# Reordering the hand-offs between engines around the output projection and the first feed-forward tiles: start of the mixer low parts, PSUM bank order, down-projection preparation, Strassen operand sums

A Trainium2 kernel in raw Bass, reviewed for correctness before it was run.

## The reference

~~~python
import jax, jax.numpy as jnp
from jax import lax
import numpy as np
D_MODEL = 1024
BATCH = 1
SEQ = 1024
DEPTH = 1
HEAD_DIM = 64
N_Q_HEADS = D_MODEL // HEAD_DIM
N_KV_HEADS = N_Q_HEADS // 4
GQA_GROUP = N_Q_HEADS // N_KV_HEADS
ATTN_WIDTH = N_Q_HEADS * HEAD_DIM
KV_WIDTH = N_KV_HEADS * HEAD_DIM
WINDOW = 128
BLOCK = 128
CONV_WIDTH = D_MODEL
CONV_K = 3
D_FF = -(-8 * D_MODEL // (3 * 256)) * 256
SPLIT_SIZES = (ATTN_WIDTH, KV_WIDTH, KV_WIDTH, CONV_WIDTH, CONV_WIDTH, CONV_WIDTH, D_MODEL, D_MODEL)
IN_WIDTH = sum(SPLIT_SIZES)
SPLIT_POINTS = np.cumsum(SPLIT_SIZES)[:-1].tolist()
ALPHA = (2.0 * DEPTH) ** 0.25
BETA = (8.0 * DEPTH) ** -0.25
LN_EPS = 1e-5
NEG_INF = -1e30
kernel_name = "hybrid_shortconv_swa_sink_alibi_deepnorm"
def layer_norm(x, g, b):
    xf = x.astype(jnp.float32)
    mu = jnp.mean(xf, axis=-1, keepdims=True)
    var = jnp.mean(jnp.square(xf - mu), axis=-1, keepdims=True)
    y = (xf - mu) * lax.rsqrt(var + LN_EPS) * g.astype(jnp.float32) + b.astype(jnp.float32)
    return y.astype(x.dtype)
def alibi_slopes(n_heads):
    return np.array([2.0 ** (-8.0 * (i + 1) / n_heads) for i in range(n_heads)], dtype=np.float32)
def short_conv_mixer(b_gate, c_gate, h, conv_w):
    u = c_gate * h
    rhs = conv_w[:, None, :].astype(u.dtype)
    y = lax.conv_general_dilated(u, rhs, window_strides=(1,), padding=[(CONV_K - 1, 0)],
                                 dimension_numbers=('NWC', 'WIO', 'NWC'),
                                 feature_group_count=CONV_WIDTH)
    return b_gate * y
def sliding_window_attention(q, k, v, sinks):
    bsz, seq = q.shape[0], q.shape[1]
    nblk = seq // BLOCK
    qb = q.reshape(bsz, nblk, BLOCK, N_KV_HEADS, GQA_GROUP, HEAD_DIM)
    def band(t):
        tb = t.reshape(bsz, nblk, BLOCK, N_KV_HEADS, HEAD_DIM)
        prev = jnp.pad(tb[:, :-1], ((0, 0), (1, 0), (0, 0), (0, 0), (0, 0)))
        return jnp.concatenate([prev, tb], axis=2)
    kb, vb = band(k), band(v)
    scores = jnp.einsum('bnqkgd,bnskd->bnkgqs', qb, kb).astype(jnp.float32) * (HEAD_DIM ** -0.5)
    qi = np.arange(BLOCK)[:, None]
    kj = np.arange(2 * BLOCK)[None, :]
    dist = BLOCK + qi - kj
    in_window = (dist >= 0) & (dist < WINDOW)
    key_pos = (np.arange(nblk)[:, None] - 1) * BLOCK + np.arange(2 * BLOCK)[None, :]
    valid = in_window[None] & (key_pos >= 0)[:, None, :]
    slopes = alibi_slopes(N_Q_HEADS).reshape(N_KV_HEADS, GQA_GROUP)
    bias = -slopes[:, :, None, None] * np.abs(dist).astype(np.float32)[None, None]
    scores = jnp.where(valid[None, :, None, None], scores + bias, NEG_INF)
    sink = sinks.astype(jnp.float32).reshape(N_KV_HEADS, GQA_GROUP)[:, :, None, None]
    m = jnp.maximum(jnp.max(scores, axis=-1, keepdims=True), sink)
    p = jnp.exp(scores - m)
    probs = p / (jnp.sum(p, axis=-1, keepdims=True) + jnp.exp(sink - m))
    out = jnp.einsum('bnkgqs,bnskd->bnqkgd', probs.astype(v.dtype), vb)
    return out.reshape(bsz, seq, ATTN_WIDTH)
def setup_inputs(seed: int = 0) -> dict:
    key = jax.random.key(seed)
    ks = jax.random.split(key, 13)
    f32 = jnp.float32
    x = jax.random.normal(ks[0], (BATCH, SEQ, D_MODEL), f32)
    w_in = jax.random.normal(ks[1], (DEPTH, D_MODEL, IN_WIDTH), f32) * D_MODEL ** -0.5
    conv_w = jax.random.normal(ks[2], (DEPTH, CONV_K, CONV_WIDTH), f32) * CONV_K ** -0.5
    attn_sinks = jax.random.normal(ks[3], (DEPTH, N_Q_HEADS), f32) * 0.5
    w_out = jax.random.normal(ks[4], (DEPTH, D_MODEL, D_MODEL), f32) * (D_MODEL ** -0.5 * BETA)
    ln1_g = 1.0 + 0.02 * jax.random.normal(ks[5], (DEPTH, D_MODEL), f32)
    ln1_b = 0.02 * jax.random.normal(ks[6], (DEPTH, D_MODEL), f32)
    w_gate = jax.random.normal(ks[7], (DEPTH, D_MODEL, D_FF), f32) * D_MODEL ** -0.5
    w_up = jax.random.normal(ks[8], (DEPTH, D_MODEL, D_FF), f32) * D_MODEL ** -0.5
    w_down = jax.random.normal(ks[9], (DEPTH, D_FF, D_MODEL), f32) * (D_FF ** -0.5 * BETA)
    ln2_g = 1.0 + 0.02 * jax.random.normal(ks[10], (DEPTH, D_MODEL), f32)
    ln2_b = 0.02 * jax.random.normal(ks[11], (DEPTH, D_MODEL), f32)
    return {"x": x, "w_in": w_in, "conv_w": conv_w, "attn_sinks": attn_sinks, "w_out": w_out,
            "ln1_g": ln1_g, "ln1_b": ln1_b, "w_gate": w_gate, "w_up": w_up, "w_down": w_down,
            "ln2_g": ln2_g, "ln2_b": ln2_b}
def reference(x, w_in, conv_w, attn_sinks, w_out, ln1_g, ln1_b, w_gate, w_up, w_down, ln2_g, ln2_b):
    bsz, seq = x.shape[0], x.shape[1]
    for l in range(DEPTH):
        proj = jnp.einsum('bsd,de->bse', x, w_in[l])
        q, k, v, cb, cc, ch, g_conv, g_attn = jnp.split(proj, SPLIT_POINTS, axis=-1)
        y_conv = short_conv_mixer(cb, cc, ch, conv_w[l])
        y_attn = sliding_window_attention(q, k, v, attn_sinks[l])
        merged = jax.nn.sigmoid(g_conv) * y_conv + jax.nn.sigmoid(g_attn) * y_attn
        mix = jnp.einsum('bse,ed->bsd', merged, w_out[l])
        x = layer_norm(ALPHA * x + mix, ln1_g[l], ln1_b[l])
        hid = jax.nn.silu(jnp.einsum('bsd,df->bsf', x, w_gate[l])) * jnp.einsum('bsd,df->bsf', x, w_up[l])
        ffn = jnp.einsum('bsf,fd->bsd', hid, w_down[l])
        x = layer_norm(ALPHA * x + ffn, ln2_g[l], ln2_b[l])
    return x.reshape(bsz, seq, D_MODEL)
_drawn_inputs = setup_inputs
def setup_inputs(seed=0):
    import zlib
    import numpy as np
    out = dict(_drawn_inputs(seed))
    spreads = {}
    factors = {'attn_sinks': 7.906, 'ln2_g': 2.923, 'ln2_b': 2.83}
    for name, (base, spread) in spreads.items():
        noise = np.random.default_rng([zlib.crc32(name.encode()), seed]).standard_normal(out[name].shape)
        drawn = base * np.exp(spread * noise) if base else spread * noise
        out[name] = __import__('jax').numpy.asarray(drawn.astype(out[name].dtype))
    for name, factor in factors.items():
        out[name] = (out[name] * factor).astype(out[name].dtype)
    return out
~~~

## The kernel before

This version passed the check below.

Parts that the change does not touch are left out, as marked.

~~~python
from contextlib import ExitStack
import numpy as np
import concourse.bass as bass
from concourse import mybir
F32 = mybir.dt.float32
F32R = mybir.dt.float32r
ALU = mybir.AluOpType
ACT = mybir.ActivationFunctionType
AX_X = mybir.AxisListType.X
P = 128
D = 1024
S = 1024
DT = D // P
HALF = 512
HD = 64
NQ, NKV = 16, 4
G = NQ // NKV
NB = S // P
DFF = 2816
FT = DFF // P
NG = FT // 2
ALPHA = 2.0 ** 0.25
EPS = 1e-5
NEG = -1e30
SCALE = HD ** -0.5
COL_Q, COL_K, COL_V = 0, D, D + NKV * HD
COL_CB = COL_V + NKV * HD
COL_CC, COL_CH, COL_GC, COL_GA = (COL_CB + D * n for n in (1, 2, 3, 4))
PRO_TILES = 4
TILES = [("q", 0), ("q", 1), ("ga", 0), ("ga", 1)] + [(x, j) for j in (0, 1) for x in ("cc", "ch", "gc", "cb")]
PRO_UNITS = [(0, 0), (1, 0), (0, 1), (1, 1), (2, 0), (2, 1), (3, 0), (3, 1)]
NT = len(TILES)
IN_TILES = PRO_TILES + NKV * NT
OUT_TILES = 2 * DT
COLS = {"q": COL_Q, "ga": COL_GA, "cc": COL_CC, "ch": COL_CH, "cb": COL_CB, "gc": COL_GC}
# ... lines 36 to 48 left out
STEPS = head_schedule()
WARM = [26, 4, 4, 4, 0]
PAIRS = 2 * (NG - 1)
FIRST_HIGH, SECOND_SUM, SECOND_LOW, THIRD_DIFF, FIRST_LOW, FIRST_SUM, FOURTH_DIFF = range(7)
U2, U3, UP0, GATE0, HID0, LOW0, UP1, PART1, SUM1, GATE1, HID1, LOW1 = range(1, 13)
STEPS_OF = 12
SOFT = 8
def turned(n, kb):
    return 0 if n == 0 else 2 * n - 1 + kb
NTURN = 2 * NB - 1
def build(nc, x, w_in, conv_w, sinks, w_out, ln1_g, ln1_b, w_gate, w_up, w_down, ln2_g, ln2_b, out):
    ctx = ExitStack()
    with ctx:
        def sem(name):
            return ctx.enter_context(nc.semaphore(name))
        def sb(stack, name, shape, dt=F32):
            return stack.enter_context(nc.sbuf_tensor(name, shape, dt))
# ... lines 66 to 149 left out
        ps = ctx.enter_context(nc.psum_tensor("ps", [P, 8, HALF], F32))
        SCORE, TURN, OUT = 3, 5, 7
# ... lines 152 to 236 left out
        BX, BY, BZ, BW = 0, 1, 2, 3
        def out_slot(v):
            return 4 + v % 2 if v in (10, 11, 14, 15) else 2 + v % 2
        def out_slot_free(v):
            return v - 1 if v < 10 else DT if v < 12 else v - 3
        def out_hi(v):
            hi = ffn_hi(out_slot(v))
            return hi if v not in (10, 11, 14, 15) else hi.rearrange("p (t c) -> p t c", c=P)
        def out_lo(v):
            lo = ffn_lo(out_slot(v))
            return lo if v not in (10, 11, 14, 15) else lo.rearrange("p (t c) -> p t c", c=P)
        OB = 4
        MEAN, VAR, INV = 6, 7, 5
        ROW_BANKS = [4, 6, 0, 2, 4, 6, 0, 2]
        def row_out(i):
            return rows[:, i % 4]
        def row_banks(i):
            return ps[:, ROW_BANKS[i]:ROW_BANKS[i] + 2, :]
        def ln2_row(n):
            return raw[:, n].rearrange("p t c -> p (t c)")
        @block.sync
        def _(sp):
# ... lines 259 to 274 left out
            with sp.Fori(0, NKV) as k:
                for i, (kind, j) in enumerate(TILES):
                    sp.wait_ge(w_lo_s, k * NT + (PRO_TILES + i - 1))
                    load_w(i % 2, w_in, k * (2 * P) + (COLS[kind] + P * j))
            def load_ffn(s):
# ... lines 280 to 339 left out
        def _(pool):
# ... lines 341 to 377 left out
            def channel_sum(q, m):
# ... lines 379 to 385 left out
                else:
                    pool.wait_ge(acc_s, 7 * q + m - 1)
                pool.tensor_tensor(acc[:], first, res[:, m, half(q)], ALU.add).then_inc(acc_s, 1)
            def even_squares(q):
                for m in (2, 4, 6):
# ... lines 391 to 394 left out
            def out_low_part(v):
                pool.wait_ge(w_hi_s, IN_TILES + v + 1)
                pool.tensor_tensor(out_lo(v), raw[:, v % 2], fp(out_hi(v)), ALU.subtract).then_inc(w_lo_s, 1)
            for v in range(DT):
                out_low_part(v + 2)
# ... lines 400 to 405 left out
            ffn_low_part(0)
            for v in range(3):
                channel_sum(1, v)
            out_low_part(14)
            channel_sum(1, 3)
            out_low_part(15)
            channel_sum(1, 4)
            ffn_low_part(1)
            channel_sum(1, 5)
            ffn_low_part(2)
            channel_sum(1, 6)
            channel_sum(1, 7)
            ffn_low_part(3)
            even_squares(1)
            def down_low_part(i, c, t):
                pool.wait_ge(wd_hi_s, i * 4 + (c + t + 1))
                pool.tensor_tensor(wd_lo[:, t], raw_d[:], fp(wd_hi[:, t]), ALU.subtract).then_inc(wd_lo_s, 1)
            def pair_weights(i, c):
                def landed(which):
                    pool.wait_ge(blk_in[which], i * 64 + 16 * (c + 1))
                def summed(n):
                    pool.wait_ge(sum_s, i * 16 + (4 * c + n))
                def low(j):
# ... lines 429 to 433 left out
                    pool.tensor_tensor(wide(ring(w_lo, n)), src, fp(wide(ring(w_hi, n))),
                                       ALU.subtract).then_inc(pl_s, 1)
                landed(A21)
                landed(A22)
                pool.tensor_tensor(w_sum[:, 0], wide(block_raw(A21)), wide(block_raw(A22)), ALU.add).then_inc(sum_s, 1)
                landed(A11)
                summed(1)
                pool.tensor_tensor(w_sum[:, 1], w_sum[:, 0], wide(block_raw(A11)), ALU.subtract).then_inc(sum_s, 1)
                low(FIRST_HIGH)
                low(SECOND_SUM)
                low(SECOND_LOW)
                pool.tensor_tensor(wide(block_raw(A21)), wide(block_raw(A11)), wide(block_raw(A21)),
                                   ALU.subtract).then_inc(sum_s, 1)
                low(THIRD_DIFF)
                low(FIRST_LOW)
                pool.wait_ge(pl_s, i * 28 + (7 * c + 2))
                pool.tensor_tensor(w_sum[:, 1], wide(block_raw(A12)), w_sum[:, 1], ALU.subtract).then_inc(sum_s, 1)
                low(FIRST_SUM)
                low(FOURTH_DIFF)
            down_low_part(0, 0, 0)
            for t in range(4):
                pool.wait_ge(dhi_s, t + 1)
                pool.tensor_tensor(a3_lo[:, t], w_sum[:, t % 2], fp(a3_hi[:, t]), ALU.subtract).then_inc(dlo_s, 1)
            down_low_part(0, 0, 1)
            for t in range(4):
                pool.wait_ge(last_hi_s, t + 1)
                pool.tensor_tensor(act_lo[:, t, half(1)], fourth[:, t * HALF:(t + 1) * HALF],
                                   fp(act_hi[:, t, half(1)]), ALU.subtract).then_inc(last_lo_s, 1)
            with pool.Fori(0, (NG - 2) // 2) as i:
                for c in range(4):
                    pair_weights(i, c)
                    down_low_part(i, 2 * (c // 2) + 2, c % 2)
                    pool.wait_ge(pl_s, i * 28 + (7 * c + 7))
            for c in range(4):
                pair_weights((NG - 2) // 2, c)
                down_low_part((NG - 2) // 2, 2 * (c // 2) + 2, c % 2)
                pool.wait_ge(pl_s, (NG - 2) // 2 * 28 + (7 * c + 7))
            pool.wait_ge(rows_in, 32)
# ... lines 472 to 475 left out
        def _(act):
            def high_part(landed, slot, free, count):
                act.wait_ge(w_in_s[slot], landed)
                if free is not None:
                    act.wait_ge(free, count)
                act.activation(w_hi[:, slot], raw[:, slot], ACT.Copy).then_inc(w_hi_s, 1)
            def x_high(i):
                act.wait_ge(x_turned, i + 1)
                st, cg = i // 2, i % 2
                act.activation(act_hi[:, 4 * cg:4 * cg + 4, blk(st)],
                               ps[:, 4 + i % 4, :].rearrange("p (c s) -> p c s", c=4), ACT.Copy).then_inc(x_hi_s, 1)
            for i in range(16):
                x_high(i)
# ... lines 489 to 509 left out
            with act.Fori(0, NKV) as k:
# ... lines 511 to 516 left out
                for step, n in STEPS:
# ... lines 518 to 549 left out
                    elif step == "turn":
                        for kb in range(1 if n == 0 else 0, 2):
                            i = k * NTURN + (turned(n, kb) + 1)
                            act.wait_ge(turn_s, i)
                            act.activation(pt_hi[:, kb], ps[:, TURN + kb, :], ACT.Copy).then_inc(pt_hi_s, 1)
                    else:
                        act.wait_ge(values_s, k * NB + (n + 1))
                        if n:
                            act.wait_ge(o_s, k * (3 * NB) + 3 * n)
                        act.activation(o_lo[:], ps[HD:P, OUT, :], ACT.Copy).then_inc(olo_s, 1)
                act.wait_ge(merge_s, k * 2 + 1)
            def mixer_high(h, m):
                act.activation(m_hi[h][:, m], res[:, m, half(h)], ACT.Copy, scale=0.5).then_inc(m_hi_s, 1)
            act.wait_ge(merge_s, 2 * NKV - 1)
            for m in range(DT):
                mixer_high(0, m)
            high_part(16 * ((IN_TILES + 1) // 2 + 1), 1, unit_s, 2 * IN_TILES)
            act.wait_ge(merge_s, 2 * NKV)
            for m in range(4):
                mixer_high(1, m)
            def ffn_high_part(s, free, count):
                act.wait_ge(fw_in[s], 16)
                act.wait_ge(free, count)
                act.activation(ffn_hi(s), ffn_raw(s), ACT.Copy).then_inc(fw_hi_s, 1)
            def squares(q, ms=range(DT)):
                for m in ms:
# ... lines 576 to 578 left out
                    dst = sq_acc[:, m] if m < 2 else sq[:, m % 2]
                    act.activation(dst, res[:, m, half(q)], ACT.Square).then_inc(sq_s, 1)
            def root(q):
                act.wait_ge(stat_s, 3 * q + 2)
                act.activation(std[:], ps[:, VAR, 0:4], ACT.Sqrt, bias=eps[:]).then_inc(std_s, 1)
            def norm_high(q, ms):
                for m in ms:
                    act.wait_ge(norm_s, 8 * q + m + 1)
                    act.activation(act_hi[:, m, half(q)], res[:, m, half(q)], ACT.Identity,
                                   bias=lnb[:, m:m + 1]).then_inc(n_hi_s, 1)
            def out_high_part(v):
                act.wait_ge(w_in_s[v % 2], 16 * ((IN_TILES + v) // 2 + 1))
                act.wait_ge(out_s, out_slot_free(v))
                act.activation(out_hi(v), raw[:, v % 2], ACT.Copy).then_inc(w_hi_s, 1)
            act.wait_ge(params_in, 16 * 6)
            out_high_part(2)
# ... lines 595 to 610 left out
            ffn_high_part(3, out_s, 14)
            def silu(h, t):
                act.wait_ge(f_s, 4 * h + 2 * t + 1)
                if h:
                    act.wait_ge(hid_s, 3 * t + 1)
                act.activation(t_g[:, t], ps[:, 2 * t, :], ACT.Tanh, scale=0.5).then_inc(silu_s, 1)
                act.wait_ge(hid_s, 6 * h + 3 * t + 2)
                act.activation(hid_hi[:, t, half(h)], u_st[:, t], ACT.Copy, scale=0.5).then_inc(silu_s, 1)
            squares(1)
            silu(0, 0)
            root(1)
            norm_high(1, range(DT))
            silu(0, 1)
            def down_high_part(i, c, t):
                act.wait_ge(wd_in, i * 64 + 16 * (c + t + 1))
                act.activation(wd_hi[:, t], raw_d[:], ACT.Copy).then_inc(wd_hi_s, 1)
            for t in range(4):
                act.wait_ge(asum_s, 3 * t + 1)
                act.activation(a1_hi[:, t], u3[:], ACT.Copy).then_inc(ahi_s, 1)
                act.wait_ge(asum_s, 3 * t + 2)
                act.activation(a2_hi[:, t], w_sum[:, 0], ACT.Copy).then_inc(ahi_s, 1)
            act.wait_ge(out_s, OUT_TILES)
            down_high_part(0, 0, 0)
            silu(1, 0)
            for t in range(4):
                act.wait_ge(diff_s, t + 1)
                act.activation(a3_hi[:, t], w_sum[:, t % 2], ACT.Copy).then_inc(dhi_s, 1)
            down_high_part(0, 0, 1)
            act.wait_ge(f_s, 8)
            for t in range(4):
                act.wait_ge(asum_s, 3 * t + 3)
                act.activation(act_hi[:, t, half(1)], fourth[:, t * HALF:(t + 1) * HALF], ACT.Copy).then_inc(last_hi_s, 1)
            silu(1, 1)
            def product_high(i, c, j):
                n = 7 * c + j
                landed = {FIRST_HIGH: A11, SECOND_LOW: A22, FIRST_LOW: A12}
                if j in landed:
                    act.wait_ge(blk_in[landed[j]], i * 64 + 16 * (c + 1))
                else:
                    act.wait_ge(sum_s, i * 16 + (4 * c + {SECOND_SUM: 2, THIRD_DIFF: 3, FIRST_SUM: 1, FOURTH_DIFF: 4}[j]))
                if n >= 4:
                    act.wait_ge(prod_s, i * 28 + (n - 3))
                src = left(j)
                if j in (FIRST_HIGH, SECOND_LOW, THIRD_DIFF, FIRST_LOW):
                    src = wide(src)
                act.activation(wide(ring(w_hi, n)), src, ACT.Copy).then_inc(ph_s, 1)
            def first_copy(i, c):
                act.wait_ge(prod_s, i * 28 + (7 * c + 1))
                act.wait_ge(pair_s, i * 48 + (STEPS_OF * c + HID0))
                act.activation(u_st[:, 0], ps[:, BX, :], ACT.Copy).then_inc(s1_s, 1)
            def gate_tanh(i, c, h):
                if h == 0:
                    act.wait_ge(prod_s, i * 28 + (7 * c + FIRST_LOW + 1))
                    act.wait_ge(pair_s, i * 48 + (STEPS_OF * c + LOW0))
                    act.activation(t_g[:, 0], ps[:, BX, :], ACT.Tanh, scale=0.5).then_inc(tanh_s, 1)
                else:
                    act.wait_ge(pair_s, i * 48 + (STEPS_OF * (c + 1) + SUM1))
                    act.activation(t_g[:, 1], u_st[:, 1], ACT.Tanh, scale=0.5).then_inc(tanh_s, 1)
            def hidden_high(i, c, h):
                act.wait_ge(pair_s, i * 48 + (STEPS_OF * (c + 1) + (HID0, HID1)[h]))
                act.wait_ge(d_s, i * 32 + 16 * (c // 2 + 1))
                act.activation(hid_hi[:, c % 2, half(h)], t_g[:, h], ACT.Copy, scale=0.5).then_inc(hh_s, 1)
# ... lines 673 to 710 left out
            def row_scale(i):
                act.wait_ge(inv2_s, i + 1)
                act.wait_ge(rgam_s, i + 1)
                act.activation(row_out(i), row_out(i), ACT.Copy, scale=inv2[:, i % 2:i % 2 + 1]).then_inc(rscl_s, 1)
            def row_act(i):
                if i:
# ... lines 717 to 721 left out
        def _(dve):
            dve.wait_ge(tables, 13)
            for i in range(16):
# ... lines 725 to 727 left out
                dve.tensor_tensor(act_lo[dst], ps[:, 4 + i % 4, :].rearrange("p (c s) -> p c s", c=4),
                                  fp(act_hi[dst]), ALU.subtract).then_inc(x_lo_s, 1)
            for i in range(4):
                j, h = PRO_UNITS[i]
                dve.wait_ge(v_turned, i + 1)
                src = ps[:, 3 + i % 2, :].rearrange("p (b e d) -> p e b d", b=4, e=2)
                for e in range(2):
                    dst = res[:, 2 * (2 * j + e) + 1, 4 * HD * h:4 * HD * (h + 1)].rearrange("p (b d) -> p b d", b=4)
                    dve.tensor_copy(dst, src[:, e]).then_inc(v_kept, 1)
            dve.wait_ge(params_in, 16 * 6)
            with dve.Fori(0, NKV) as k:
                def prep_done(n):
                    dve.wait_ge(prep_dve, k * 9 + n)
                dve.wait_ge(prep_act, k * 2 + 1)
                dve.tensor_tensor(ks_lo[:], res[:, bass.ds(k * 2, 1), :].rearrange("p a s -> p (a s)"),
                                  fp(ks_hi[:]), ALU.subtract).then_inc(prep_dve, 1)
                dve.wait_ge(prep_act, k * 2 + 2)
                dve.tensor_tensor(vs[:, :, HD:2 * HD],
                                  res[:, bass.ds(k * 2 + 1, 1), 0:NB * HD].rearrange("p a (b d) -> p (a b) d", b=NB),
                                  fp(vs[:, :, 0:HD]), ALU.subtract).then_inc(prep_dve, 1)
                for g in range(G):
                    dve.scalar_tensor_tensor(out=bias[:, g], in0=negdist[:], scalar=slope[:, g:g + 1], in1=mask[:],
                                             op0=ALU.mult, op1=ALU.add).then_inc(prep_dve, 1)
                prep_done(6)
                dve.tensor_scalar(slope[:], slope[:], 2.0 ** (-8.0 * G / NQ), None, ALU.mult).then_inc(prep_dve, 1)
                dve.tensor_copy(snkc[:], snk[:, bass.ds(k * G, G)]).then_inc(prep_dve, 1)
                dve.tensor_copy(cwc[:], cw[:, bass.ds(k * 2, 2), :]).then_inc(prep_dve, 1)
# ... lines 755 to 797 left out
                def softmax(n):
# ... lines 799 to 808 left out
                    dve.tensor_scalar(neg_m[:], mx[:], -1.0, None, ALU.mult).then_inc(soft_s, 1)
                    dve.tensor_tensor(sink_d[:], snkc[:], mx[:], ALU.subtract).then_inc(soft_s, 1)
                def normalise(n):
                    lo = P if n == 0 else 0
# ... lines 813 to 817 left out
                    dve.tensor_tensor(prob[:, :, lo:], prob[:, :, lo:],
                                      rden[:].rearrange("p (g o) -> p g o", o=1).broadcast_to([P, G, 2 * P - lo]),
                                      ALU.mult).then_inc(soft_s, 1)
                def gate_attention(n):
                    def o_done(i):
# ... lines 823 to 827 left out
                    lo = o_lo[:].rearrange("p (j e q) -> p e j q", j=2, e=2)
                    for e in range(2):
                        dve.tensor_tensor(o_sum[e * HD:(e + 1) * HD], o_ps[:, e], lo[:, e], ALU.add).then_inc(o_s, 1)
                    o_done(2)
                    dve.wait_ge(ga_s, k * 4 + 4)
                    dve.scalar_tensor_tensor(out=tga[:, :, blk(n)], in0=tga[:, :, blk(n)], scalar=1.0,
                                             in1=o_sum[:], op0=ALU.add, op1=ALU.mult).then_inc(o_s, 1)
                for step, n in STEPS:
                    if step == "unit":
                        unit(n)
                    elif step == "scores":
                        softmax(n)
                        normalise(n)
                    elif step == "turn":
                        for kb in range(1 if n == 0 else 0, 2):
                            dve.wait_ge(pt_hi_s, k * NTURN + (turned(n, kb) + 1))
                            dve.tensor_tensor(pt_lo[:, kb], ps[:, TURN + kb, :], fp(pt_hi[:, kb]),
                                              ALU.subtract).then_inc(pt_lo_s, 1)
                    else:
                        gate_attention(n)
                soft_done(NB - 1, SOFT)
                conv_done(1, 12)
                dve.wait_ge(o_s, k * (3 * NB) + 3 * NB)
            def mixer_low(h, m):
                dve.wait_ge(m_hi_s, DT * h + m + 1)
                dve.scalar_tensor_tensor(out=m_lo[h][:, m], in0=res[:, m, half(h)], scalar=0.5,
                                         in1=fp(m_hi[h][:, m]), op0=ALU.mult, op1=ALU.subtract).then_inc(m_lo_s, 1)
            def x_sum(h, m):
                dve.wait_ge(m_lo_s, DT * h + m + 1)
                dve.tensor_tensor(res[:, m, half(h)], fp(act_hi[:, m, half(h)]), fp(act_lo[:, m, half(h)]),
                                  ALU.add).then_inc(xsum_s, 1)
            def centre(q):
                def odd_squares(m):
                    dve.wait_ge(sq_s, 8 * q + m + 1)
                    if m > 3:
                        dve.wait_ge(odd_s, 3 * q + m // 2 - 1)
                    dve.tensor_tensor(sq_acc[:, 1], sq_acc[:, 1], sq[:, 1], ALU.add).then_inc(odd_s, 1)
                dve.wait_ge(stat_s, 3 * q + 1)
                for m in range(DT):
                    tile = res[:, m, half(q)]
                    dve.tensor_tensor(tile, tile, ps[:, MEAN, :], ALU.subtract).then_inc(cen_s, 1)
                    if m == 5:
                        odd_squares(3)
                odd_squares(5)
                odd_squares(7)
            def invert(q):
                dve.wait_ge(std_s, q + 1)
                dve.reciprocal(inv[:], std[:]).then_inc(inv_s, 1)
            def norm_low(q, m):
                dve.wait_ge(n_hi_s, 8 * q + m + 1)
                dve.scalar_tensor_tensor(out=act_lo[:, m, half(q)], in0=res[:, m, half(q)], scalar=lnb[:, m:m + 1],
                                         in1=fp(act_hi[:, m, half(q)]), op0=ALU.add,
                                         op1=ALU.subtract).then_inc(n_lo_s, 1)
            def normalise_half(q, ms):
                dve.wait_ge(stat_s, 3 * q + 3)
                dve.wait_ge(sq_s, 8 * q + 8)
                for m in ms:
                    tile = res[:, m, half(q)]
                    dve.scalar_tensor_tensor(out=tile, in0=tile, scalar=lng[:, m:m + 1], in1=ps[:, INV, :],
                                             op0=ALU.mult, op1=ALU.mult).then_inc(norm_s, 1)
                    if m > ms[0]:
                        norm_low(q, m - 1)
                norm_low(q, ms[-1])
            dve.memset(inv[:], 0.0).then_inc(res_s, OB)
            for m in range(DT):
                mixer_low(0, m)
            for v in range(OUT_TILES):
                h, m = v // DT, v % DT
                if h == 0:
                    x_sum(0, m)
                dve.wait_ge(out_s, v + 1)
                dve.wait_ge(xsum_s, DT * 2 if h else 2 * m + 1)
                dve.scalar_tensor_tensor(out=res[:, m, half(h)], in0=res[:, m, half(h)], scalar=ALPHA,
                                         in1=ps[:, v % OB, :], op0=ALU.mult, op1=ALU.add).then_inc(res_s, 1)
                if h == 0:
                    mixer_low(1, m)
                    x_sum(1, m)
                if v == DT + 1:
                    dve.wait_ge(res_s, OB + DT)
                    centre(0)
                if v == DT + 3:
                    invert(0)
                if v in (DT + 4, DT + 5):
                    normalise_half(0, range(4 * (v - DT - 4), 4 * (v - DT - 3)))
            def hidden(h, t):
                dve.wait_ge(silu_s, 4 * h + 2 * t + 1)
                if h:
                    dve.wait_ge(hid_s, 3 * t + 3)
                dve.scalar_tensor_tensor(out=u_st[:, t], in0=t_g[:, t], scalar=1.0, in1=ps[:, 2 * t, :],
                                         op0=ALU.add, op1=ALU.mult).then_inc(hid_s, 1)
                dve.wait_ge(f_s, 4 * h + 2 * t + 2)
                dve.wait_ge(hid_s, 6 * h + 3 * t + 1)
                dve.tensor_tensor(u_st[:, t], u_st[:, t], ps[:, 2 * t + 1, :], ALU.mult).then_inc(hid_s, 1)
                dve.wait_ge(silu_s, 4 * h + 2 * t + 2)
                dve.scalar_tensor_tensor(out=hid_lo[:, t, half(h)], in0=u_st[:, t], scalar=0.5,
                                         in1=fp(hid_hi[:, t, half(h)]), op0=ALU.mult,
                                         op1=ALU.subtract).then_inc(hid_s, 1)
            def token_sums(t):
                if t:
                    dve.wait_ge(alo_s, 2 * t)
                dve.tensor_tensor(u3[:], res[:, t, half(1)], res[:, t, half(0)], ALU.subtract).then_inc(asum_s, 1)
                dve.wait_ge(asum_s, 3 * t + 1)
                dve.scalar_tensor_tensor(out=w_sum[:, 0], in0=res[:, 4 + t, half(1)], scalar=lnb[:, 4 + t:5 + t],
                                         in1=u3[:], op0=ALU.add, op1=ALU.subtract).then_inc(asum_s, 1)
                dve.wait_ge(asum_s, 3 * t + 2)
                if t == 0:
                    dve.wait_ge(fw_lo_s, 4)
                dve.scalar_tensor_tensor(out=fourth[:, t * HALF:(t + 1) * HALF], in0=res[:, 4 + t, half(0)],
                                         scalar=lnb[:, 4 + t:5 + t], in1=w_sum[:, 0], op0=ALU.add,
                                         op1=ALU.subtract).then_inc(asum_s, 1)
                dve.wait_ge(ahi_s, 2 * t + 1)
                dve.tensor_tensor(a1_lo[:, t], u3[:], fp(a1_hi[:, t]), ALU.subtract).then_inc(alo_s, 1)
                dve.wait_ge(ahi_s, 2 * t + 2)
                dve.tensor_tensor(a2_lo[:, t], w_sum[:, 0], fp(a2_hi[:, t]), ALU.subtract).then_inc(alo_s, 1)
            def depth_difference(t):
                if t == 0:
                    dve.wait_ge(f_s, 6)
                    dve.wait_ge(alo_s, 8)
                    dve.wait_ge(ab_s, 2)
                if t >= 2:
                    dve.wait_ge(dlo_s, t - 1)
                dve.scalar_tensor_tensor(out=w_sum[:, t % 2], in0=res[:, 4 + t, half(1)], scalar=b_diff[:, t:t + 1],
                                         in1=res[:, t, half(1)], op0=ALU.add, op1=ALU.subtract).then_inc(diff_s, 1)
            dve.tensor_scalar(alpha_b[:], lnb[:], ALPHA, None, ALU.mult).then_inc(ab_s, 1)
            dve.tensor_tensor(b_diff[:], lnb[:, 4:8], lnb[:, 0:4], ALU.subtract).then_inc(ab_s, 1)
            dve.wait_ge(res_s, OB + OUT_TILES)
            centre(1)
            hidden(0, 0)
            invert(1)
            normalise_half(1, range(DT))
            hidden(0, 1)
            dve.wait_ge(norm_s, 2 * DT)
            for t in range(4):
                token_sums(t)
            hidden(1, 0)
            for t in range(4):
                depth_difference(t)
            hidden(1, 1)
            dve.wait_ge(diff_s, 4)
            dve.wait_ge(asum_s, 12)
            dve.memset(inv[:], 0.0).then_inc(pair_s, STEPS_OF)
            def add_down(i, c, v, how):
                h, m = v // DT, v % DT
                tile = res[:, m, half(h)]
                dve.wait_ge(d_s, i * 32 + (16 * c + v + 1))
                if how == "first":
                    dve.scalar_tensor_tensor(out=tile, in0=tile, scalar=ALPHA, in1=ps[:, 4 + v % 4, :], op0=ALU.mult,
                                             op1=ALU.add).then_inc(add_s, 1)
                elif how == "biased":
                    dve.scalar_tensor_tensor(out=tile, in0=tile, scalar=alpha_b[:, m:m + 1], in1=ps[:, 4 + v % 4, :],
                                             op0=ALU.add, op1=ALU.add).then_inc(add_s, 1)
                else:
                    dve.tensor_tensor(tile, tile, ps[:, 4 + v % 4, :], ALU.add).then_inc(add_s, 1)
            for v in range(2 * DT):
                add_down(0, 0, v, "first")
            def pair(i, c, down=None):
                def product_done(j):
                    dve.wait_ge(prod_s, i * 28 + (7 * c + j + 1))
                def done(step):
                    dve.wait_ge(pair_s, i * 48 + (STEPS_OF * (c + 1) + step))
                def low(h):
                    dve.wait_ge(hh_s, i * 8 + (2 * c + h + 1))
                    dve.scalar_tensor_tensor(out=hid_lo[:, c % 2, half(h)], in0=t_g[:, h], scalar=0.5,
                                             in1=fp(hid_hi[:, c % 2, half(h)]), op0=ALU.mult,
                                             op1=ALU.subtract).then_inc(pair_s, 1)
                u1, u2 = u_st[:, 0], u_st[:, 1]
                x, y, z, w = (ps[:, b, :] for b in (BX, BY, BZ, BW))
                product_done(SECOND_SUM)
                dve.wait_ge(s1_s, i * 4 + (c + 1))
                dve.tensor_tensor(u2, u1, y, ALU.add).then_inc(pair_s, 1)
                product_done(THIRD_DIFF)
                dve.tensor_tensor(u3[:], u1, y, ALU.add).then_inc(pair_s, 1)
                done(U3)
                dve.tensor_tensor(u1, u3[:], w, ALU.add).then_inc(pair_s, 1)
                dve.wait_ge(tanh_s, i * 8 + (2 * c + 1))
                dve.scalar_tensor_tensor(out=t_g[:, 0], in0=t_g[:, 0], scalar=1.0, in1=x, op0=ALU.add,
                                         op1=ALU.mult).then_inc(pair_s, 1)
                done(GATE0)
                dve.tensor_tensor(t_g[:, 0], t_g[:, 0], u1, ALU.mult).then_inc(pair_s, 1)
                low(0)
                product_done(FIRST_SUM)
# ... lines 1009 to 1082 left out
        def _(pe):
# ... lines 1084 to 1144 left out
            with pe.Fori(0, NKV) as k:
# ... lines 1146 to 1189 left out
                pe.wait_ge(o_s, k * (3 * NB) + (3 * NB - 1))
            def mean(q):
                pe.wait_ge(acc_s, 7 * (q + 1))
                pe.matmul(ps[:, MEAN, :], mean_of[:], acc[:], start=True, stop=True).then_inc(stat_s, 1)
            def variance(q):
                pe.wait_ge(even_s, 3 * (q + 1))
                pe.wait_ge(odd_s, 3 * (q + 1))
# ... lines 1197 to 1200 left out
                last.then_inc(stat_s, 1)
            def spread(q):
                pe.wait_ge(inv_s, q + 1)
                for b in range(4):
                    last = pe.matmul(ps[:, INV, blk(b)], inv[:, b:b + 1].broadcast_to([P, P]), ident[:],
                                     start=True, stop=True)
                last.then_inc(stat_s, 1)
            def project_out(h, v, w, bank, at={}):
                pe.wait_ge(w_lo_s, v + (IN_TILES + 1))
                pe.wait_ge(res_s, v + 1)
                return product(ps[:, bank, :], lambda t: out_hi(w)[:, t], lambda t: out_lo(w)[:, t],
                               lambda t: m_hi[h][:, t], lambda t: m_lo[h][:, t], DT,
                               weave(at, lambda t: pe.wait_ge(m_lo_s, DT * h + t + 1))).then_inc(out_s, 1)
            with pe.Fori(0, DT // OB) as i:
                for e in range(OB):
                    project_out(0, i * OB + e, e, e)
            for v in range(DT, 2 * DT):
                project_out(1, v, v, v % OB, {DT + 1: {0: lambda: mean(0)}, DT + 3: {7: lambda: variance(0)},
                                              DT + 4: {4: lambda: spread(0)}}.get(v, {}))
            def gate_up(h, s, ready=None):
                if h == 0:
                    pe.wait_ge(fw_lo_s, s + 1)
                w_h, w_l = ffn_hi(s), ffn_lo(s)
                product(ps[:, s, :], lambda t: w_h[:, t], lambda t: w_l[:, t],
                        lambda t: act_hi[:, t, half(h)], lambda t: act_lo[:, t, half(h)], DT,
                        ready).then_inc(f_s, 1)
            def down(i, c, h, m):
                v = h * DT + m
                if m == 0:
                    pe.wait_ge(wd_lo_s, i * 4 + (2 * c + 2))
                    if c:
                        pe.wait_ge(pair_s, i * 48 + (STEPS_OF * (2 * c) + (LOW0, LOW1)[h]))
                    else:
                        pe.wait_ge(hid_s, 6 * (h + 1))
                if v >= 4:
                    pe.wait_ge(add_s, i * 32 + (16 * c + v - 3))
                product(ps[:, 4 + v % 4, :], lambda t: wd_hi[:, t, blk(m)], lambda t: wd_lo[:, t, blk(m)],
                        lambda t: hid_hi[:, t, half(h)], lambda t: hid_lo[:, t, half(h)], 2).then_inc(d_s, 1)
            head_hooks = {0: {5: lambda: mean(1)}, 2: {1: lambda: variance(1), 6: lambda: spread(1)}}
            for s in range(4):
                pe.wait_ge(res_s, OUT_TILES + s + 1)
                gate_up(0, s, weave(head_hooks.get(s, {}),
                                    (lambda t: pe.wait_ge(n_lo_s, t + 1)) if s == 0 else None))
            for s in range(4):
                pe.wait_ge(hid_s, 3 * (s // 2) + 1 + s % 2)
                gate_up(1, s, (lambda t: pe.wait_ge(n_lo_s, DT + t + 1)) if s == 0 else None)
            for h in range(2):
                for m in range(DT):
                    down(0, 0, h, m)
            def pair_product(i, c, j):
# ... lines 1251 to 1254 left out
                if j == FIRST_HIGH:
                    pe.wait_ge(pair_s, before + GATE0)
                elif j == SECOND_SUM:
                    pe.wait_ge(pair_s, before + SUM1)
                elif j == THIRD_DIFF:
                    pe.wait_ge(pair_s, now + U2)
                elif j == FIRST_LOW:
                    pe.wait_ge(s1_s, i * 4 + (c + 1))
                elif j == FOURTH_DIFF:
                    pe.wait_ge(pair_s, now + U3)
                bank = {FIRST_HIGH: BX, SECOND_SUM: BY, SECOND_LOW: BW, THIRD_DIFF: BY, FIRST_LOW: BX, FIRST_SUM: BZ,
                        FOURTH_DIFF: BY}[j]
# ... lines 1267 to 1313 left out
_INS = ["x", "w_in", "conv_w", "attn_sinks", "w_out", "ln1_g", "ln1_b", "w_gate", "w_up", "w_down", "ln2_g", "ln2_b"]
def kernel(**inputs):
# ... lines 1316 to 1319 left out
    for name in _INS:
        a = np.ascontiguousarray(inputs[name])
        arrays[f"in_{name}"] = a
        args.append(nc.dram_tensor(f"in_{name}", a.shape, mybir.dt.from_np(a.dtype), kind="ExternalInput").ap())
    out = nc.dram_tensor("out", (1, S, D), F32, kind="ExternalOutput").ap()
# ... lines 1325 to 1328 left out
~~~

## The change

The change shortens the stalls at two seams of the kernel. The last head is peeled out of the Vector loop, so the low parts of the first mixer half are made before the last projection unit is drained. The output projection then starts early on banks 0, 1 and 3, and takes bank 2 last.
In the feed-forward head, the first two down-projection weight tiles are split earlier. Six of the first down-projection adds are interleaved with the second half's hidden work and the `depth_difference` steps. The `fourth` operand is finished before the `a3` differences, so the staging memory is released sooner for the pair blocks.

~~~diff
--- before.py
+++ after.py
@@ -245,8 +245,10 @@
         def out_lo(v):
             lo = ffn_lo(out_slot(v))
             return lo if v not in (10, 11, 14, 15) else lo.rearrange("p (t c) -> p t c", c=P)
         OB = 4
+        def out_bank(v):
+            return (0, 1, 3, 2)[v % OB]
         MEAN, VAR, INV = 6, 7, 5
         ROW_BANKS = [4, 6, 0, 2, 4, 6, 0, 2]
         def row_out(i):
             return rows[:, i % 4]
@@ -411,11 +413,11 @@
             out_low_part(15)
             channel_sum(1, 4)
             ffn_low_part(1)
             channel_sum(1, 5)
-            ffn_low_part(2)
             channel_sum(1, 6)
             channel_sum(1, 7)
+            ffn_low_part(2)
             ffn_low_part(3)
             even_squares(1)
             def down_low_part(i, c, t):
                 pool.wait_ge(wd_hi_s, i * 4 + (c + t + 1))
@@ -450,16 +452,16 @@
                 pool.tensor_tensor(w_sum[:, 1], wide(block_raw(A12)), w_sum[:, 1], ALU.subtract).then_inc(sum_s, 1)
                 low(FIRST_SUM)
                 low(FOURTH_DIFF)
             down_low_part(0, 0, 0)
-            for t in range(4):
-                pool.wait_ge(dhi_s, t + 1)
-                pool.tensor_tensor(a3_lo[:, t], w_sum[:, t % 2], fp(a3_hi[:, t]), ALU.subtract).then_inc(dlo_s, 1)
             down_low_part(0, 0, 1)
             for t in range(4):
                 pool.wait_ge(last_hi_s, t + 1)
                 pool.tensor_tensor(act_lo[:, t, half(1)], fourth[:, t * HALF:(t + 1) * HALF],
                                    fp(act_hi[:, t, half(1)]), ALU.subtract).then_inc(last_lo_s, 1)
+            for t in range(4):
+                pool.wait_ge(dhi_s, t + 1)
+                pool.tensor_tensor(a3_lo[:, t], w_sum[:, t % 2], fp(a3_hi[:, t]), ALU.subtract).then_inc(dlo_s, 1)
             with pool.Fori(0, (NG - 2) // 2) as i:
                 for c in range(4):
                     pair_weights(i, c)
                     down_low_part(i, 2 * (c // 2) + 2, c % 2)
@@ -562,9 +564,10 @@
                 act.activation(m_hi[h][:, m], res[:, m, half(h)], ACT.Copy, scale=0.5).then_inc(m_hi_s, 1)
             act.wait_ge(merge_s, 2 * NKV - 1)
             for m in range(DT):
                 mixer_high(0, m)
-            high_part(16 * ((IN_TILES + 1) // 2 + 1), 1, unit_s, 2 * IN_TILES)
+                if m == 5:
+                    high_part(16 * ((IN_TILES + 1) // 2 + 1), 1, unit_s, 2 * IN_TILES)
             act.wait_ge(merge_s, 2 * NKV)
             for m in range(4):
                 mixer_high(1, m)
             def ffn_high_part(s, free, count):
@@ -619,29 +622,30 @@
             squares(1)
             silu(0, 0)
             root(1)
             norm_high(1, range(DT))
-            silu(0, 1)
             def down_high_part(i, c, t):
                 act.wait_ge(wd_in, i * 64 + 16 * (c + t + 1))
                 act.activation(wd_hi[:, t], raw_d[:], ACT.Copy).then_inc(wd_hi_s, 1)
+            act.wait_ge(out_s, OUT_TILES)
+            down_high_part(0, 0, 0)
+            silu(0, 1)
             for t in range(4):
                 act.wait_ge(asum_s, 3 * t + 1)
                 act.activation(a1_hi[:, t], u3[:], ACT.Copy).then_inc(ahi_s, 1)
                 act.wait_ge(asum_s, 3 * t + 2)
                 act.activation(a2_hi[:, t], w_sum[:, 0], ACT.Copy).then_inc(ahi_s, 1)
-            act.wait_ge(out_s, OUT_TILES)
-            down_high_part(0, 0, 0)
+                if t == 1:
+                    down_high_part(0, 0, 1)
             silu(1, 0)
-            for t in range(4):
-                act.wait_ge(diff_s, t + 1)
-                act.activation(a3_hi[:, t], w_sum[:, t % 2], ACT.Copy).then_inc(dhi_s, 1)
-            down_high_part(0, 0, 1)
             act.wait_ge(f_s, 8)
             for t in range(4):
                 act.wait_ge(asum_s, 3 * t + 3)
                 act.activation(act_hi[:, t, half(1)], fourth[:, t * HALF:(t + 1) * HALF], ACT.Copy).then_inc(last_hi_s, 1)
             silu(1, 1)
+            for t in range(4):
+                act.wait_ge(diff_s, t + 1)
+                act.activation(a3_hi[:, t], w_sum[:, t % 2], ACT.Copy).then_inc(dhi_s, 1)
             def product_high(i, c, j):
                 n = 7 * c + j
                 landed = {FIRST_HIGH: A11, SECOND_LOW: A22, FIRST_LOW: A12}
                 if j in landed:
@@ -734,9 +738,13 @@
                 for e in range(2):
                     dst = res[:, 2 * (2 * j + e) + 1, 4 * HD * h:4 * HD * (h + 1)].rearrange("p (b d) -> p b d", b=4)
                     dve.tensor_copy(dst, src[:, e]).then_inc(v_kept, 1)
             dve.wait_ge(params_in, 16 * 6)
-            with dve.Fori(0, NKV) as k:
+            def mixer_low(h, m):
+                dve.wait_ge(m_hi_s, DT * h + m + 1)
+                dve.scalar_tensor_tensor(out=m_lo[h][:, m], in0=res[:, m, half(h)], scalar=0.5,
+                                         in1=fp(m_hi[h][:, m]), op0=ALU.mult, op1=ALU.subtract).then_inc(m_lo_s, 1)
+            def head(k, ahead=None):
                 def prep_done(n):
                     dve.wait_ge(prep_dve, k * 9 + n)
                 dve.wait_ge(prep_act, k * 2 + 1)
                 dve.tensor_tensor(ks_lo[:], res[:, bass.ds(k * 2, 1), :].rearrange("p a s -> p (a s)"),
@@ -833,8 +841,10 @@
                     dve.scalar_tensor_tensor(out=tga[:, :, blk(n)], in0=tga[:, :, blk(n)], scalar=1.0,
                                              in1=o_sum[:], op0=ALU.add, op1=ALU.mult).then_inc(o_s, 1)
                 for step, n in STEPS:
                     if step == "unit":
+                        if n == 2 * NT - 1 and ahead is not None:
+                            ahead()
                         unit(n)
                     elif step == "scores":
                         softmax(n)
                         normalise(n)
@@ -847,12 +857,15 @@
                         gate_attention(n)
                 soft_done(NB - 1, SOFT)
                 conv_done(1, 12)
                 dve.wait_ge(o_s, k * (3 * NB) + 3 * NB)
-            def mixer_low(h, m):
-                dve.wait_ge(m_hi_s, DT * h + m + 1)
-                dve.scalar_tensor_tensor(out=m_lo[h][:, m], in0=res[:, m, half(h)], scalar=0.5,
-                                         in1=fp(m_hi[h][:, m]), op0=ALU.mult, op1=ALU.subtract).then_inc(m_lo_s, 1)
+            def mixer_first():
+                dve.memset(inv[:], 0.0).then_inc(res_s, OB - 1)
+                for m in range(DT):
+                    mixer_low(0, m)
+            with dve.Fori(0, NKV - 1) as k:
+                head(k)
+            head(NKV - 1, mixer_first)
             def x_sum(h, m):
                 dve.wait_ge(m_lo_s, DT * h + m + 1)
                 dve.tensor_tensor(res[:, m, half(h)], fp(act_hi[:, m, half(h)]), fp(act_lo[:, m, half(h)]),
                                   ALU.add).then_inc(xsum_s, 1)
@@ -887,19 +900,17 @@
                                              op0=ALU.mult, op1=ALU.mult).then_inc(norm_s, 1)
                     if m > ms[0]:
                         norm_low(q, m - 1)
                 norm_low(q, ms[-1])
-            dve.memset(inv[:], 0.0).then_inc(res_s, OB)
-            for m in range(DT):
-                mixer_low(0, m)
+            dve.memset(inv[:], 0.0).then_inc(res_s, 1)
             for v in range(OUT_TILES):
                 h, m = v // DT, v % DT
                 if h == 0:
                     x_sum(0, m)
                 dve.wait_ge(out_s, v + 1)
                 dve.wait_ge(xsum_s, DT * 2 if h else 2 * m + 1)
                 dve.scalar_tensor_tensor(out=res[:, m, half(h)], in0=res[:, m, half(h)], scalar=ALPHA,
-                                         in1=ps[:, v % OB, :], op0=ALU.mult, op1=ALU.add).then_inc(res_s, 1)
+                                         in1=ps[:, out_bank(v), :], op0=ALU.mult, op1=ALU.add).then_inc(res_s, 1)
                 if h == 0:
                     mixer_low(1, m)
                     x_sum(1, m)
                 if v == DT + 1:
@@ -908,21 +919,25 @@
                 if v == DT + 3:
                     invert(0)
                 if v in (DT + 4, DT + 5):
                     normalise_half(0, range(4 * (v - DT - 4), 4 * (v - DT - 3)))
-            def hidden(h, t):
+            def hidden_up(h, t):
                 dve.wait_ge(silu_s, 4 * h + 2 * t + 1)
                 if h:
                     dve.wait_ge(hid_s, 3 * t + 3)
                 dve.scalar_tensor_tensor(out=u_st[:, t], in0=t_g[:, t], scalar=1.0, in1=ps[:, 2 * t, :],
                                          op0=ALU.add, op1=ALU.mult).then_inc(hid_s, 1)
                 dve.wait_ge(f_s, 4 * h + 2 * t + 2)
                 dve.wait_ge(hid_s, 6 * h + 3 * t + 1)
                 dve.tensor_tensor(u_st[:, t], u_st[:, t], ps[:, 2 * t + 1, :], ALU.mult).then_inc(hid_s, 1)
+            def hidden_low(h, t):
                 dve.wait_ge(silu_s, 4 * h + 2 * t + 2)
                 dve.scalar_tensor_tensor(out=hid_lo[:, t, half(h)], in0=u_st[:, t], scalar=0.5,
                                          in1=fp(hid_hi[:, t, half(h)]), op0=ALU.mult,
                                          op1=ALU.subtract).then_inc(hid_s, 1)
+            def hidden(h, t):
+                hidden_up(h, t)
+                hidden_low(h, t)
             def token_sums(t):
                 if t:
                     dve.wait_ge(alo_s, 2 * t)
                 dve.tensor_tensor(u3[:], res[:, t, half(1)], res[:, t, half(0)], ALU.subtract).then_inc(asum_s, 1)
@@ -947,26 +962,8 @@
                 if t >= 2:
                     dve.wait_ge(dlo_s, t - 1)
                 dve.scalar_tensor_tensor(out=w_sum[:, t % 2], in0=res[:, 4 + t, half(1)], scalar=b_diff[:, t:t + 1],
                                          in1=res[:, t, half(1)], op0=ALU.add, op1=ALU.subtract).then_inc(diff_s, 1)
-            dve.tensor_scalar(alpha_b[:], lnb[:], ALPHA, None, ALU.mult).then_inc(ab_s, 1)
-            dve.tensor_tensor(b_diff[:], lnb[:, 4:8], lnb[:, 0:4], ALU.subtract).then_inc(ab_s, 1)
-            dve.wait_ge(res_s, OB + OUT_TILES)
-            centre(1)
-            hidden(0, 0)
-            invert(1)
-            normalise_half(1, range(DT))
-            hidden(0, 1)
-            dve.wait_ge(norm_s, 2 * DT)
-            for t in range(4):
-                token_sums(t)
-            hidden(1, 0)
-            for t in range(4):
-                depth_difference(t)
-            hidden(1, 1)
-            dve.wait_ge(diff_s, 4)
-            dve.wait_ge(asum_s, 12)
-            dve.memset(inv[:], 0.0).then_inc(pair_s, STEPS_OF)
             def add_down(i, c, v, how):
                 h, m = v // DT, v % DT
                 tile = res[:, m, half(h)]
                 dve.wait_ge(d_s, i * 32 + (16 * c + v + 1))
@@ -977,9 +974,34 @@
                     dve.scalar_tensor_tensor(out=tile, in0=tile, scalar=alpha_b[:, m:m + 1], in1=ps[:, 4 + v % 4, :],
                                              op0=ALU.add, op1=ALU.add).then_inc(add_s, 1)
                 else:
                     dve.tensor_tensor(tile, tile, ps[:, 4 + v % 4, :], ALU.add).then_inc(add_s, 1)
-            for v in range(2 * DT):
+            dve.tensor_scalar(alpha_b[:], lnb[:], ALPHA, None, ALU.mult).then_inc(ab_s, 1)
+            dve.tensor_tensor(b_diff[:], lnb[:, 4:8], lnb[:, 0:4], ALU.subtract).then_inc(ab_s, 1)
+            dve.wait_ge(res_s, OB + OUT_TILES)
+            centre(1)
+            hidden(0, 0)
+            invert(1)
+            normalise_half(1, range(DT))
+            hidden(0, 1)
+            dve.wait_ge(norm_s, 2 * DT)
+            for t in range(4):
+                token_sums(t)
+            hidden_up(1, 0)
+            add_down(0, 0, 0, "first")
+            hidden_low(1, 0)
+            add_down(0, 0, 1, "first")
+            hidden_up(1, 1)
+            add_down(0, 0, 2, "first")
+            hidden_low(1, 1)
+            for t in range(4):
+                depth_difference(t)
+                if t < 3:
+                    add_down(0, 0, 3 + t, "first")
+            dve.wait_ge(diff_s, 4)
+            dve.wait_ge(asum_s, 12)
+            dve.memset(inv[:], 0.0).then_inc(pair_s, STEPS_OF)
+            for v in range(6, 2 * DT):
                 add_down(0, 0, v, "first")
             def pair(i, c, down=None):
                 def product_done(j):
                     dve.wait_ge(prod_s, i * 28 + (7 * c + j + 1))
@@ -1212,11 +1234,11 @@
                                lambda t: m_hi[h][:, t], lambda t: m_lo[h][:, t], DT,
                                weave(at, lambda t: pe.wait_ge(m_lo_s, DT * h + t + 1))).then_inc(out_s, 1)
             with pe.Fori(0, DT // OB) as i:
                 for e in range(OB):
-                    project_out(0, i * OB + e, e, e)
+                    project_out(0, i * OB + e, e, out_bank(e))
             for v in range(DT, 2 * DT):
-                project_out(1, v, v, v % OB, {DT + 1: {0: lambda: mean(0)}, DT + 3: {7: lambda: variance(0)},
+                project_out(1, v, v, out_bank(v), {DT + 1: {0: lambda: mean(0)}, DT + 3: {7: lambda: variance(0)},
                                               DT + 4: {4: lambda: spread(0)}}.get(v, {}))
             def gate_up(h, s, ready=None):
                 if h == 0:
                     pe.wait_ge(fw_lo_s, s + 1)
@@ -1235,9 +1257,9 @@
                 if v >= 4:
                     pe.wait_ge(add_s, i * 32 + (16 * c + v - 3))
                 product(ps[:, 4 + v % 4, :], lambda t: wd_hi[:, t, blk(m)], lambda t: wd_lo[:, t, blk(m)],
                         lambda t: hid_hi[:, t, half(h)], lambda t: hid_lo[:, t, half(h)], 2).then_inc(d_s, 1)
-            head_hooks = {0: {5: lambda: mean(1)}, 2: {1: lambda: variance(1), 6: lambda: spread(1)}}
+            head_hooks = {0: {5: lambda: mean(1)}, 2: {3: lambda: variance(1)}, 3: {0: lambda: spread(1)}}
             for s in range(4):
                 pe.wait_ge(res_s, OUT_TILES + s + 1)
                 gate_up(0, s, weave(head_hooks.get(s, {}),
                                     (lambda t: pe.wait_ge(n_lo_s, t + 1)) if s == 0 else None))
~~~

## The check

The check is the build for the chip, then a run in the instruction-level simulator with its race detector on. The run must end, and the outputs must be finite and agree with the reference within bounds. The ways it can end:

A. it passes
B. a data race: two accesses to the same memory (SBUF, PSUM or DRAM) that nothing orders, a PSUM bank conflict among them
C. a semaphore race: a wait that different increments can meet, or an increment or clear that is not ordered with a wait and can change what the wait sees
D. deadlock or hang: instructions wait on each other for ever, whether the build finds the cycle, the simulator stops, or the run times out
E. NaN or inf turns up in an output or on the way
F. wrong values: finite, but they differ from the reference by more than the check allows
G. a read of memory that was never written or still holds another tile's data, or an access out of bounds
H. the build refuses the kernel: no space, an operand or instruction that the hardware rules do not allow, or a check of the builder such as low-precision accumulation
I. the chip stops the program with an error

## The review, before the run

**Output projection banks.** `out_bank` gives 0, 1, 3, 2.
- `res_s` is now 3 after `mixer_first` and 4 after the last head. `project_out` waits for `v + 1`, so v = 0..2 may start early, while v = 3 (bank 2) waits for the second memset.
- Unit 23 must sit in bank 2. That fits three unit banks and 24 units per head, but the unit code is hidden.
- Bank 3 is SCORE. It is free once the last softmax has been read.

**Gate/up banks.** `gate_up(0, 2)` writes bank 2 after `res_s >= 19`, which now proves only v = 14 (bank 3). Tile v = 15 in bank 2 needs 20. The `mean(1)` hook in `gate_up(0, 0)` waits for `acc_s >= 14`, which needs the channel sum of the last tile, so the read is ordered. Safe.

**Deadlock around `mixer_first`.** Vector waits for all eight `m_hi_s` before unit 23.
- Scalar needs `merge_s >= 7` and, after m = 5, `unit_s >= 104`. The second is PE's own completion and does not need Vector's unit 23.
- This is safe if no attention step that Scalar depends on follows unit 23 in STEPS. That schedule is hidden.
- Placement of `m_lo[0]` over head buffers is also hidden.

**Feed-forward order, traced.**
- `hid_s` still runs 1..12 in the same order.
- `add_down(0)` needs `d_s >= 1`, hence `wd_lo_s >= 2`, hence `down_high_part(0, 0, 1)`. Scalar now issues that after t = 1 of the operand loop, before `silu(1, 0)`.
- `hidden_up(1, 1)` needs `silu_s >= 7`, behind `f_s >= 8` and `asum_s >= 12`; both are reachable.
- `depth_difference(2)` and `(3)` need `dlo_s` 1 and 2, which follow `silu(1, 1)`. No cycle.

**Early adds on `res`.** v = 0..5 overwrite half 0 of m = 0..5. The `token_sums` reads of those tiles are covered by `asum_s` waits up to 11. `depth_difference` reads only half 1. Tile m = 7 still follows `asum_s >= 12`. Safe.

**`spread(1)` and `variance(1)`** moved later. `normalise_half(1)` still waits for `stat_s >= 6`. Safe.

**Least trusted: `w_sum` on GpSimd.** `a3_lo` for t = 2 reads `w_sum[:, 0]`. It is now followed directly by `pair_weights`, which writes `w_sum[:, 0]` after only `landed(A21)` and `landed(A22)`.
- GpSimd never waits on `dlo_s`. Vector's waits on it stop at 2, so they never cover the t = 2 read (increment 3).
- The `dhi_s` waits order Scalar's reads, not GpSimd's own.
- In the old order `a3_lo` came before the `last_lo_s` reads of `fourth`. `fourth` is indexed flat as 4 × 512, exactly the size of `raw`, so the pair blocks very likely land in it and their DMA must wait for `last_lo_s`. That made `landed` cover `a3_lo` as well.
- The swap puts `a3_lo` after `last_lo_s`, so this path no longer covers it.

The kernel treats same-engine write-after-read as needing a semaphore:
- `prep_done(6)` before rescaling `slope`;
- `alo_s` before rewriting `u3`;
- `m_lo_s` in `x_sum`;
- `pool.wait_ge(pl_s, i * 28 + (7 * c + 2))` before rewriting `w_sum[:, 1]`;
- the `7 * c + 7` wait before each later `pair_weights`.

Only the first entry into `pair_weights` lacks such a wait. `w_sum[:, 1]` is protected by `summed(1)` behind it in queue order. In-order execution would probably still give right values, so any failure would be the detector's report. If the detector accepts program order on one engine, the version passes.

**Numerics** are unchanged: same operations, same accumulation order per tile.

Chances: A 0.34, B 0.53, C 0.02, D 0.06, E 0.01, F 0.01, G 0.01, H 0.02, I 0.00.

Forecast: B

## The result

The version failed with a data race.

~~~text
RaceCondition: Single-core race (core 0)
WRITE(w_sum) without proper synchronization with prior op READ(w_sum) which is Pool instruction #127, but this WRITE is only synchronized with Pool instructions through #126.
Prior Instruction I-643 :  PL TensorTensor wait:S[act_diff_hi]>=3 out=[dt.float32r@a3_lo_set+1024:[[2048, 128], [1, 512]]] in=[dt.float32@w_sum_set:[[1024, 128], [1, 512]], dt.float32@a3_hi_set+1024:[[2048, 128], [1, 512]]] op=AluOpType.subtract  update:S[act_diff_lo]++1
Current Instruction I-657 :  PL TensorTensor wait:S[pair_block_landed3]>=R[Pool_tmp_653] out=[dt.float32@w_sum_set:[[1024, 128], [1, 512]]] in=[dt.float32@raw_set+1024:[[2048, 128], [1, 512]], dt.float32@raw_set+1536:[[2048, 128], [1, 512]]] op=AluOpType.add  update:S[weight_sum]++1
~~~

## The repair

A later version passed the same check. Against the failing version:

~~~diff
--- before.py
+++ after.py
@@ -455,18 +455,19 @@
             down_low_part(0, 0, 0)
             down_low_part(0, 0, 1)
             for t in range(4):
                 pool.wait_ge(last_hi_s, t + 1)
                 pool.tensor_tensor(act_lo[:, t, half(1)], fourth[:, t * HALF:(t + 1) * HALF],
                                    fp(act_hi[:, t, half(1)]), ALU.subtract).then_inc(last_lo_s, 1)
             for t in range(4):
                 pool.wait_ge(dhi_s, t + 1)
                 pool.tensor_tensor(a3_lo[:, t], w_sum[:, t % 2], fp(a3_hi[:, t]), ALU.subtract).then_inc(dlo_s, 1)
+            pool.wait_ge(dlo_s, 4)
             with pool.Fori(0, (NG - 2) // 2) as i:
                 for c in range(4):
                     pair_weights(i, c)
                     down_low_part(i, 2 * (c // 2) + 2, c % 2)
                     pool.wait_ge(pl_s, i * 28 + (7 * c + 7))
             for c in range(4):
                 pair_weights((NG - 2) // 2, c)
                 down_low_part((NG - 2) // 2, 2 * (c // 2) + 2, c % 2)
                 pool.wait_ge(pl_s, (NG - 2) // 2 * 28 + (7 * c + 7))
~~~

## Why

**The two accesses.** The message names two GpSimd instructions on `w_sum`.

- I-643 waits for `act_diff_hi >= 3`, reads `w_sum_set` at offset 0 and writes `a3_lo_set+1024`. With 512 columns per t, this is t = 2 of `pool.tensor_tensor(a3_lo[:, t], w_sum[:, t % 2], ...)`. 2 % 2 is 0, so it reads `w_sum[:, 0]`.
- I-657 adds `raw_set+1024` and `raw_set+1536` into `w_sum_set` at offset 0. This is the first operation of `pair_weights`: `pool.tensor_tensor(w_sum[:, 0], wide(block_raw(A21)), wide(block_raw(A22)), ALU.add)`.

Every later `pair_weights` follows a wait `pool.wait_ge(pl_s, i * 28 + (7 * c + 7))` on GpSimd's own completions. So the conflict belongs to the first entry, c = 0 of the first trip.

**Why the detector stops at #126.** The `a3_lo` loop issues four GpSimd instructions in a row. If t = 2 is #127, then t = 1 is #126. In the lines shown, GpSimd learns how far its own `a3_lo` loop has come through this chain:

1. `depth_difference(3)` on Vector waits for `dlo_s >= 2`, the completion of t = 1 (#126).
2. It then raises `diff_s` to 4.
3. Scalar waits for `diff_s >= 4` and raises `dhi_s` to 4.
4. GpSimd's t = 3 waits for `dhi_s >= 4`.

The chain carries exactly two `dlo_s` increments back. Vector has no reason to wait for a third, because it writes `w_sum[:, t % 2]` only up to t = 3. Nothing then waits for increment 3 before `pair_weights` writes `w_sum[:, 0]`. `landed(A21)` and `landed(A22)` prove that DMA data has arrived, and with it whatever those loads waited for; by the message, that did not reach increment 3.

**Why the earlier version passed.** It ran `a3_lo` before the `last_lo_s` loop. The tool shows that blocks A21 and A22 live in `raw_set`, whose row is 2048 elements. `fourth` is indexed as 4 × 512 elements, and `token_sums` waits for `fw_lo_s >= 4` before its first write to it. Both facts suggest that `fourth` shares `raw`.

If so, the block loads had to wait for `last_lo_s`. A landed block then proved that every GpSimd instruction up to that loop was done, `a3_lo` included. The change moved `a3_lo` behind that loop, and the incidental cover was lost. The placement of `fourth` and the load's waits are in lines left out, so this step is an inference.

**The repair.** Its one line is `pool.wait_ge(dlo_s, 4)` before the `Fori`. All four increments come from earlier GpSimd instructions, so the wait can be met. Once it passes, all four reads of `w_sum` are finished. It adds a real ordering, so it is a cure within the checker's model and does not hide the pair from the check. It also covers t = 3's read of `w_sum[:, 1]`.

The repaired version keeps everything else: the `out_bank` order, the peeled last head, the early `res_s` increments, the early down-projection adds and the moved `variance(1)` and `spread(1)` hooks. It passes, so none of those caused a failure of this check.

**Not settled.** The evidence does not show which hidden wait covered the read before. It also does not show whether the failing version's output values would have been right.

## On a chip

Probably only the checker objects. The Trainium skill's GPSIMD Engine Reference says each core serves its own 16 partitions and finishes its share of one instruction before starting the next; the hazard it reports is a read of partitions that a different core wrote. Here both instructions are elementwise on the same partitions, with t = 3's subtraction between them, so harmlessness is an inference from that page and no chip run is shown.

## The review in hindsight

The review was right in letter, buffer, slot and trip. The deciding step was counting the consumers of `dlo_s`: "Vector's waits on it stop at 2, so they never cover the t = 2 read (increment 3)". It then asked what had covered that read in the old order, and found that the swap put `a3_lo` behind `last_lo_s`.

One sentence is too short: "The `dhi_s` waits order Scalar's reads, not GpSimd's own." The wait `dhi_s >= 4` does carry GpSimd's own progress, through Scalar and Vector, as far as t = 1. That is why the message says #126 and not something earlier. Following the chain would have given the detector's exact limit, but would not have changed the verdict.

The review kept 0.34 for a pass in case the detector accepts program order on one engine. The waits it listed itself, such as `alo_s` before rewriting `u3` and `pl_s` before rewriting `w_sum[:, 1]`, already spoke against that.

## What to carry to other kernels

When a block of instructions moves within one engine's queue, list every buffer it reads and find the next write to each, same-engine writes included. For each pair, name the wait that proves the read complete and count which increment it reaches. A wait for other data may have covered the read only because the read stood ahead of that data's release. Two alternating slots deserve a count to the last trip, since a producer that waits before each write just for the previous reader of that slot has, after n trips, waited no further than increment n - 2.
